# A change to a kernel

A Trainium2 kernel in raw Bass. Each change is traced through the code before it is run; then its result is given, and at the end why.

## The inputs

From the reference program:

~~~python
D_MODEL = 1024
BATCH = 1
SEQ = 512
DEPTH = 2
N_A_LAYERS = DEPTH // 2
N_B_LAYERS = DEPTH - N_A_LAYERS
FOX_HEADS = 16
FOX_HEAD_DIM = D_MODEL // FOX_HEADS
FOX_WIDTH = FOX_HEADS * FOX_HEAD_DIM
FOX_IN_COLS = 3 * FOX_WIDTH + FOX_HEADS
MLA_HEADS = 8
QK_NOPE_DIM = 128
QK_ROPE_DIM = 64
V_HEAD_DIM = 128
Q_LORA_RANK = 384
KV_LORA_RANK = 256
ROPE_BASE = 10000.0
D_FF = 4 * D_MODEL
Q_BLOCK = 128
EPS = 1e-6
DEPTH_2 = 1
N_BRANCH = 4
MIX = D_MODEL // 4
ML_HEADS = 4
ML_DH = MIX // ML_HEADS
ML_CHUNK = 64
GLA_HEADS = 4
GLA_DH = MIX // GLA_HEADS
GLA_RANK = 16
GLA_TAU = 16.0
GLA_CHUNK = 16
CONF_WIDTH = 31
SC_WIDTH = 3
FFN_WIDTH = 3
FFN_HIDDEN = ((8 * D_MODEL // 3 + 255) // 256) * 256
IN_WIDTH = sum(w for _, w in IN_SPLITS)
_drawn_inputs = setup_inputs
def setup_inputs(seed=0):
    out = dict(first_inputs(seed))
    for name, value in second_inputs(seed + 1).items():
        if name != "x":
            out[name + "_2"] = value
    return out
def setup_inputs(seed=0):
    import zlib
    import numpy as np
    out = dict(_drawn_inputs(seed))
    spreads = {}
    factors = {'norm_mix_g': 3.139,
     'kv_norm_g': 8.0,
     'mla_kv_a_norm_g': 7.94,
     'mla_q_a_norm_g': 8.0,
     'tm_post_g_2': 3.706,
     'cm_pre_g_2': 2.943,
     'cm_post_g_2': 4.022,
     'ml_i_bias_2': 64.0,
     'ml_f_bias_2': 51.592,
     'ml_norm_g_2': 8.0,
     'gla_a_bias_2': 6.506,
     'gla_norm_g_2': 8.0,
     'conf_dw_b_2': 8.0,
     'conf_ln_g_2': 8.0,
     'conf_ln_b_2': 44.5,
     'conf_out_b_2': 30.17,
     'merge_gate_b_2': 8.0}
    for name, (base, spread) in spreads.items():
        noise = np.random.default_rng([zlib.crc32(name.encode()), seed]).standard_normal(out[name].shape)
        drawn = base * np.exp(spread * noise) if base else spread * noise
        out[name] = __import__('jax').numpy.asarray(drawn.astype(out[name].dtype))
    for name, factor in factors.items():
        out[name] = (out[name] * factor).astype(out[name].dtype)
    return out
~~~

## The kernel

This version passes the check below. Parts that the changes do not touch are left out, as marked.

~~~python
from contextlib import ExitStack
import numpy as np
import concourse.bass as bass
from concourse import mybir
F32 = mybir.dt.float32
F32R = mybir.dt.float32r
BF16 = mybir.dt.bfloat16
I32 = mybir.dt.int32
ACT = mybir.ActivationFunctionType
ALU = mybir.AluOpType
AX_X = mybir.AxisListType.X
P = 128
T = 512
D = 1024
KT = D // P
PANEL = KT * P
QB = T // P
EPS = 1e-6
BIG = 1e30
FOX_HEADS = 16
FOX_DH = D // FOX_HEADS
# ... lines 22 to 29 left out
QKT = Q_RANK // P
# ... lines 31 to 36 left out
HEADS = 4
DH = MIX // HEADS
GLA_RANK = 16
GLA_TAU = 16.0
GLA_CHUNK = 32
# ... lines 42 to 60 left out
PANEL0, at = {}, 0
# ... lines 62 to 71 left out
LAST = 4
HALVES = [slice(h * T // 2, (h + 1) * T // 2) for h in range(2)]
FF_ORDER = (("u", 0), ("u", 1), ("d", 0), ("u", 2), ("d", 1), ("u", 3), ("d", 2), ("d", 3))
FFN2_ORDER = (("u", 0), ("u", 1), ("d", 0), ("u", 2), ("d", 1), ("d", 2))
VEC_COLS = (
    ("mix_g0", KT), ("mix_g1", KT), ("ff_g0", KT), ("ff_g1", KT), ("kv_g", KT), ("final_g", KT),
    ("kva_g", KVKT), ("qa_g", QKT), ("ada_b", 6 * KT), ("tm_pre_g", KT), ("tm_post_g", KT),
# ... lines 79 to 85 stand in the diff
    VEC[_name] = at
    at += _n
# ... lines 88 to 94 left out
def lay_out(i):
# ... lines 96 to 100 left out
        for part in range(3):
# ... lines 102 to 112 left out
    s.append(panels(np.concatenate([w, swapped], axis=1)))
# ... lines 114 to 124 left out
    at = 8 * MIX + 2 * HEADS
# ... lines 126 to 135 left out
    for part in (conf, sc, ml, gla):
# ... lines 137 to 141 left out
    for j in range(KT):
        cols = slice(j * P, (j + 1) * P)
# ... lines 144 to 146 left out
        s.append(one_panel(np.concatenate(branch, axis=0)))
    up, down = f["ffn_w_up_2"][0], f["ffn_w_down_2"][0]
    first = np.cumsum((0,) + FFN2_CHUNKS)
    s.append(panels(f["w_o_2"][0]))
    begun = EARLY_W // 2
    out["wearly"] = np.concatenate(
        [one_panel(up[:, (p % 2) * HID + p // 2 * P:(p % 2) * HID + (p // 2 + 1) * P]).reshape(P, PANEL) for p in range(EARLY_W)],
        axis=1)
# ... lines 155 to 181 left out
        put(name, x)
    v[0:FOX_HEADS, VEC["fox_bf"]] = f["fox_b_f"][0]
# ... lines 184 to 190 stand in the diff
    out["ident"] = np.eye(P, dtype=np.float32)
# ... lines 192 to 197 stand in the diff
    out["chunk_start"] = np.tile((np.arange(T) % GLA_CHUNK != 0).astype(np.float32), (P, 1))
    inv = 1.0 / (ROPE_BASE ** (np.arange(0, ROPE, 2, dtype=np.float32) / np.float32(ROPE)))
    ang = np.arange(T, dtype=np.float32)[:, None] * inv[None, :].astype(np.float32)
    cos, sin = np.cos(ang).T.astype(np.float32), np.sin(ang).T.astype(np.float32)
    out["rope"] = np.concatenate([cos, cos, -sin, sin], axis=0)
    sel = np.zeros((HEADS, HEADS * P), np.float32)
# ... lines 204 to 207 left out
class Steps:
    def __init__(self, sem):
        self.sem, self.count, self.moved = sem, 0, 0
    def mark(self, ins):
        ins.then_inc(self.sem, 1)
        self.count += 1
        return self.moved + self.count
# ... lines 215 to 221 left out
def program(nc, d, out, crow):
    with ExitStack() as ctx:
        def sb(name, shape, dt=F32):
            return ctx.enter_context(nc.sbuf_tensor(name, shape, dt))
        def sem(name):
            return ctx.enter_context(nc.semaphore(name))
# ... lines 228 to 237 left out
        ident = sb("ident", [P, P])
        mask_q = sb("mask_q", [P, P])
        ident_b, mask_b = sb("ident_b", [P, P], BF16), sb("mask_b", [P, P], BF16)
        mean_sq = sb("mean_sq", [P, P])
        small = sb("small", [P, 64])
# ... lines 243 to 245 left out
        bank = [ctx.enter_context(nc.psum_tensor(f"bank{i}", [P, T], F32)) for i in range(8)]
        acc = bank[0:2]
        s_bank = bank[2:5]
        t_bank = bank[5:7]
        c_bank = bank[7]
        def ar(i, n=1):
            return arena[:, i:i + n, :].rearrange("p a t -> p (a t)")
        def col(name, k=0):
            return vec[:, VEC[name] + k:VEC[name] + k + 1]
        rstd, ssum = ar(0), ar(2)
        sq = [ar(3), ar(4)]
        eps = col("eps")
# ... lines 258 to 291 left out
        sq_g, ssum_g, rstd_f = [ar(12), ar(13)], ar(14), ar(31)
# ... lines 293 to 334 left out
        def gate_at(j, m, b):
            return early_gate[BRANCHES * j + b] if isinstance(j, int) and j < 2 else gate[m][b]
# ... lines 337 to 346 stand in the diff
        narrow_hi, narrow_lo = ([e[1][:, h * PANEL // 2:(h + 1) * PANEL // 2] for h in range(2)] for e in (early_hi, early_lo))
        up_bank = acc + s_bank[0:2]
        last_bank = acc + s_bank[0:2]
        last_hi, last_lo = ([b[0][:, 2 * p:2 * p + 2, :].rearrange("p a t -> p (a t)") for p in range(LAST - 2)] + [w[0], w[1]]
# ... lines 351 to 353 left out
        rmin, rsum, rinv = small[:, 0:8], small[:, 8:16], small[:, 16:24]
        P_AT = [P * i * (i + 1) // 2 for i in range(QB)]
# ... lines 356 to 365 left out
        mm_done, acc_free = sem("mm_done"), sem("acc_free")
        prep_hi, prep_lo = sem("prep_hi"), sem("prep_lo")
        norm_sum, norm_rstd, root_ln = sem("norm_sum"), sem("norm_rstd"), sem("root_ln")
        f_mm, f_abs, f_ln, f_cum = (sem(n) for n in ("f_mm", "f_abs", "f_ln", "f_cum"))
        crow_out, ones_set = sem("crow_out"), sem("ones_set")
# ... lines 371 to 384 left out
        u_out, u_sum, xu_sum, mix_mean = (sem(n) for n in ("u_out", "u_sum", "xu_sum", "mix_mean"))
        x_sq, x_sum, res_sq, res_sum, gain_step = (sem(n) for n in ("x_sq", "x_sum", "res_sq", "res_sum", "gain_step"))
# ... lines 387 to 403 left out
        gu_ready, gu_read, g_state, g_out = (sem(n) for n in ("gu_ready", "gu_read", "g_state", "g_out"))
# ... lines 405 to 411 stand in the diff
        N_CONST2 = 6
        TILES = {name: n for name, n in RUNS}
        TILES["mla"], TILES["merge"] = 4 * MLA_HEADS, 2 * BRANCHES * KT
        TILE0, before = {}, 0
        for name, _ in RUNS:
            TILE0[name] = before
            before += TILES[name]
        FREE0 = dict(TILE0, w_o=TILE0["mix_in"], ffn2=TILE0["mix_in"] + KT)
# ... lines 420 to 422 left out
        PREP0 = {"fox": 0, "ff_a": KT, "mla": 2 * KT, "cq": 3 * KT, "ckv": 3 * KT + QKT,
# ... lines 424 to 427 left out
        NORM = {"fox": 0, "ff_a": 1, "mla": 2, "cq": 3, "ckv": 4, "ff_b": 5, "x2": 6,
                "final": 7, "mix_y": 8, "cm": 9, "ffn_y": 10}
        HID0 = {"ff_a": 0, "ff_b": FF_CHUNKS * KT, "ffn2": 2 * FF_CHUNKS * KT}
        HID_AT = [sum(FFN2_CHUNKS[:c]) for c in range(len(FFN2_CHUNKS))]
        FFN2_STEPS, first = [], 0
# ... lines 433 to 442 left out
        def _(sp):
# ... lines 444 to 496 left out
            for k in range(0, KT, 2):
                sp.wait_ge(x_done, 3 * KT + k + 1)
                sp.dma_start(out[:, k * T + T // 2:(k + 1) * T], x[:, k, HALVES[1]]).then_inc(out_done, 16)
            sp.wait_ge(out_done, 16 * 2 * KT)
        @block.gpsimd
        def _(pool):
            pool.memset(fz[1], 1.0).then_inc(ones_set, 1)
            pool.memset(mean_sq[:], 1.0 / D).then_inc(ones_set, 1)
            pool.wait_ge(ones_set, 2)
# ... lines 506 to 508 left out
            def rows(p, m):
                for h in range(2):
                    pool.dma_start(c_row[m][h], crow[bass.ds(2 * p + h, 1), 0, :].to_broadcast([P, T])).then_inc(crow_in[m], 16)
            rows(0, 0)
            rows(1, 1)
            with pool.Fori(1, FOX_PAIRS // 2) as pp:
                for m in range(2):
                    pool.wait_ge(row_min, 12 * pp + (6 * m - 6))
                    rows(2 * pp + m, m)
            pool.wait_ge(ctx_lo, FOX_PAIRS)
            pool.dma_start(ada_c, d["cvec"].to_broadcast([P, D])).then_inc(ada_cin, 16)
# ... lines 520 to 525 stand in the diff
                pool.dma_start(dst, d[name]).then_inc(const2_in, 16)
            pool.memset(zeros, 0.0).then_inc(pads_set, 1)
            for _, _, run in VT_RUNS[0] + VT_RUNS[1]:
# ... lines 529 to 534 left out
            for w in gla_w:
                pool.memset(w, 0.0).then_inc(gw_set, 1)
# ... lines 537 to 544 stand in the diff
                for k in range(n):
                    if before_k is not None:
                        before_k(k)
                    c = at + k * step
                    whi, wlo = w_hi[slot][:, c:c + width], w_lo[slot][:, c:c + width]
                    nc.tensor.matmul(dst, whi, rhs_hi(k), start=(k == 0), stop=False)
# ... lines 551 to 556 stand in the diff
                if not (isinstance(t, int) and t < 2):
                    pe.wait_ge(acc_free, t - 1)
            def tile(g, t, slot, buf, n=KT, before_k=None, free=None):
                panel_ready(g)
                bank_free(t if free is None else free)
                products(acc[slot][:], slot, n, lambda k: b_hi[buf][:, k, :],
                         lambda k: b_lo[buf][:, k, :], 0, P, before_k=before_k).then_inc(mm_done, 1)
            def begin(run, p, buf, k0, k1):
# ... lines 565 to 567 left out
                for k in range(k0, k1):
# ... lines 569 to 573 left out
                    last = nc.tensor.matmul(dst, wlo, b_hi[buf][:, k, :], start=False, stop=(k == KT - 1),
                                            skip_group_check=True)
# ... lines 576 to 589 left out
            def ready_k(base):
                return lambda k: pe.wait_ge(prep_lo, base + k + 1)
            def sum_squares(norm, prepared, squares=ssum):
                pe.wait_ge(prep_lo, prepared)
                if norm == "fox":
                    pe.wait_ge(ones_set, 2)
                else:
                    pe.wait_ge(norm_rstd, NORM[norm])
                    pe.wait_ge(ctx_lo, CTX0["mla"] + (MLA_HEADS if NORM[norm] >= NORM["ff_b"] else 0))
                nc.tensor.matmul(c_bank[:], mean_sq[:], squares, start=True, stop=True).then_inc(norm_sum, 1)
            def logits(n, m):
                for u, rows in enumerate(((3,), (2,), (1, 0))):
                    if not (isinstance(n, int) and n == 0):
                        pe.wait_ge(p_exp, 3 * n + (u - 2))
                    for qb in rows:
# ... lines 605 to 608 left out
                        nc.tensor.matmul(dst, qa[m][0][:, q], ka[m][0][:, 0:w], start=(qb != 0), stop=False,
                                         skip_group_check=True)
                        nc.tensor.matmul(dst, qa[m][1][:, q], k_rope[:, 0:w], start=False, stop=False,
                                         skip_group_check=True)
# ... lines 613 to 673 left out
            def pair_context(a, vm, c_end):
                pe.wait_ge(t_free, c_end)
                for kb in range(QB):
                    w = T - P * kb
                    for h in range(2):
                        rows = slice(FOX_DH * h, FOX_DH * (h + 1))
                        last = nc.tensor.matmul(c_bank[rows, P * kb:T],
                                                v_tok[vm][:, P * kb + FOX_DH * h:P * kb + FOX_DH * (h + 1)],
                                                probs_t[h][:, T_AT[kb]:T_AT[kb] + w], start=(kb == 0), stop=(kb == QB - 1),
                                                skip_group_check=True)
# ... lines 684 to 690 left out
            def fox_step(pp, m, attend=True, late=True, start=False):
# ... lines 692 to 694 left out
                if start:
                    def ready(k):
# ... lines 697 to 700 left out
                        pe.wait_ge(prep_lo, k + 1)
# ... lines 702 to 711 left out
                if attend:
                    pe.wait_ge(acc_free, 3 * p - 1)
# ... lines 714 to 723 left out
                    pair_logits(p - 1, o, 2)
# ... lines 725 to 730 stand in the diff
            with pe.Fori(1, FOX_PAIRS // 2) as pp:
# ... lines 732 to 735 left out
            pe.wait_ge(acc_free, 3 * FOX_PAIRS - 1)
# ... lines 737 to 778 left out
            def mla_step(h, m, project=True, attend=True, late=True):
# ... lines 780 to 795 left out
                if attend:
                    pe.wait_ge(acc_free, t - 1)
# ... lines 798 to 810 left out
            pe.wait_ge(norm_rstd, NORM["ckv"] + 1)
# ... lines 812 to 818 left out
            pe.wait_ge(acc_free, TILE0["mla_out"] - 1)
# ... lines 820 to 830 left out
                begin("mla_out", p, 0, MLA_HEADS - 1, MLA_HEADS)
# ... lines 832 to 838 stand in the diff
                half, w, n = f // (KT // 2), slice(f * P, (f + 1) * P), slice(f % (KT // 2) * P, (f % (KT // 2) + 1) * P)
                pe.wait_ge(h_hi, f + 1)
                for dst, hi, lo in ((s_bank[2], narrow_hi[half][:, n], narrow_lo[half][:, n]),
                                    (acc[0], early_hi[0][:, w], early_lo[0][:, w])):
                    nc.tensor.matmul(dst[:], hi, b_hi[0][:, f, :], start=(f == 0), stop=False, skip_group_check=True)
                    nc.tensor.matmul(dst[:], lo, b_hi[0][:, f, :], start=False, stop=False, skip_group_check=True)
                pe.wait_ge(h_lo, f + 1)
                last = nc.tensor.matmul(s_bank[2][:], narrow_hi[half][:, n], b_lo[0][:, f, :], start=False, stop=(f == KT - 1),
                                        skip_group_check=True)
                if f % (KT // 2) == KT // 2 - 1:
                    last.then_inc(mm_done, 1)
                last = nc.tensor.matmul(acc[0][:], early_hi[0][:, w], b_lo[0][:, f, :], start=False, stop=(f == KT - 1),
                                        skip_group_check=True)
# ... lines 852 to 889 left out
            def key_queries(h):
                c, rows = h // 2, slice(DH * (h % 2), DH * (h % 2 + 1))
# ... lines 892 to 1011 left out
            def chunk_outputs(c):
# ... lines 1013 to 1016 left out
                for blk in range(QB):
                    w = slice(P * blk, P * (blk + 1))
                    for m in range(2):
                        rows = slice(DH * m, DH * (m + 1))
                        nc.tensor.matmul(c_bank[rows, w], gla_vt[c][:, P * blk + DH * m:P * blk + DH * (m + 1)],
                                         gla_w[m][:, w], start=(blk == 0), stop=False, skip_group_check=True)
                for i in range(1, CHUNKS):
                    w = slice(GLA_CHUNK * i, GLA_CHUNK * (i + 1))
                    for m in range(2):
                        rows = slice(DH * m, DH * (m + 1))
# ... lines 1027 to 1072 left out
            branch_tiles(KT - 1, 1)
            pe.wait_ge(branch_read, BRANCHES * (KT - 1) + 1)
# ... lines 1075 to 1099 stand in the diff
                bank_free(f0 + 1)
                def two(p, f):
                    w = slice(f * P, (f + 1) * P)
                    nc.tensor.matmul(up_bank[p][:], early_hi[p][:, w], b_hi[0][:, f, :], start=(f == 0), stop=False,
                                     skip_group_check=True)
                    nc.tensor.matmul(up_bank[p][:], early_lo[p][:, w], b_hi[0][:, f, :], start=False, stop=False,
                                     skip_group_check=True)
                def third(p, f):
                    ins = nc.tensor.matmul(up_bank[p][:], early_hi[p][:, f * P:(f + 1) * P], b_lo[0][:, f, :], start=False,
                                           stop=(f == KT - 1), skip_group_check=True)
                    if f == KT - 1:
                        ins.then_inc(mm_done, 1)
# ... lines 1112 to 1123 left out
                for s in range(2):
                    panel_ready(g0 + EARLY_W + s)
                    pe.wait_ge(acc_free, f0 + s + 1)
                    products(acc[s][:], s, KT, lambda k: b_hi[0][:, k, :], lambda k: b_lo[0][:, k, :], 0, P).then_inc(mm_done, 1)
# ... lines 1128 to 1139 left out
            def last_tile(p, h, lead=None):
# ... lines 1141 to 1147 left out
                at = HALVES[h]
                for k in range(n):
                    if lead is not None and k == n // 2 + 1:
                        lead()
                    w = slice(k * P, (k + 1) * P)
                    dst, hi, lo = last_bank[p][:, at], b_hi[1 + c % 2][:, k, at], b_lo[1 + c % 2][:, k, at]
                    nc.tensor.matmul(dst, last_hi[p][:, w], hi, start=(k == 0), stop=False)
                    nc.tensor.matmul(dst, last_hi[p][:, w], lo, start=False, stop=False)
# ... lines 1156 to 1162 stand in the diff
                nc.tensor.matmul(c_bank[:, at], mean_sq[:], ssum[:, at], start=True, stop=False)
                pe.wait_ge(half_sq, LAST * (h + 1))
                nc.tensor.matmul(c_bank[:, at], mean_sq[:], sq[(LAST - 1) % 2][:, at], start=False, stop=True)\
                    .then_inc(norm_sum, 1)
            for p in range(LAST):
                last_tile(p, 0)
            for p in range(LAST):
# ... lines 1170 to 1172 left out
        def _(act):
            def split(half, slot, width, used, to=None):
# ... lines 1175 to 1178 left out
                nc.scalar.activation(to, w_raw[slot][:, 0:width], ACT.Copy).then_inc(w_hi_done, 1)
# ... lines 1180 to 1209 left out
            def prepare(np, src, tile_free, k, s, gain, dst, width=D):
                if tile_free is not None:
                    act.wait_ge(acc_free, tile_free)
                if not (isinstance(np, int) and np < 2):
                    act.wait_ge(prep_lo, np - 1)
                for buf, at, g in zip(dst[0], dst[1], gain):
                    g_col = vec[:, bass.ds(k + VEC[g], 1)]
                    act.activation(b_hi[buf][:, bass.ds(k + at, 1), :].rearrange("p a t -> p (a t)"), src, ACT.Copy,
                                   scale=g_col)
                act.activation(sq[s], src, ACT.Square, scale=(D / width) ** 0.5).then_inc(prep_hi, 1)
            def x_tile(k):
                return x[:, bass.ds(k, 1), :].rearrange("p a t -> p (a t)")
# ... lines 1222 to 1233 stand in the diff
                load_x(act, i)
            ready_root()
            act.wait_ge(gain_in, 16)
            for k in range(KT):
                if k % (KT // X_PARTS) == 0:
                    act.wait_ge(x_in[k // (KT // X_PARTS)], 16)
                act.activation(b_hi[0][:, k, :], x[:, k, :], ACT.Copy, scale=col("mix_g0", k)).then_inc(prep_hi, 1)
                if k == 0:
                    act.wait_ge(w_first, 16)
                    act.activation(w_hi[0][:, 0:PANEL // 2], w_raw[0][:, 0:PANEL // 2], ACT.Copy).then_inc(first_hi, 1)
                if k == 1:
                    act.wait_ge(w_in[0], 16)
                    act.activation(w_hi[0][:, PANEL // 2:PANEL], w_raw[0][:, PANEL // 2:PANEL], ACT.Copy).then_inc(w_hi_done, 1)
            act.wait_ge(vec_in, 16)
            act.wait_ge(const_in, 16 * N_CONST)
            act.activation(ws_hi, ws_raw, ACT.Copy).then_inc(ws_hi_done, 1)
            for k in range(KT):
                if k >= 2:
                    act.wait_ge(start_sum, k - 1)
                act.activation(sq[k % 2], x[:, k, :], ACT.Square).then_inc(start_sq, 1)
# ... lines 1254 to 1257 left out
            def exponentials(n, m):
                for u, rows in enumerate(((3,), (2,), (1, 0))):
                    act.wait_ge(row_min, 3 * n + (u + 1))
                    for qb in rows:
# ... lines 1262 to 1264 left out
                        last = act.activation(probs[m][:, P_AT[qb]:P_AT[qb] + w], s_bank[u][:, at:at + w], ACT.Exp,
                                              bias=rmin[:, c:c + 1], scale=-1.0, accum_out=rsum[:, c:c + 1])
# ... lines 1267 to 1437 left out
            def squares_of(norm, src, ready, count):
                def mid(j, s):
                    act.wait_ge(prep_lo, j + (PREP0[norm] - 1))
                    act.wait_ge(ready, j + (count + 1))
                    act.activation(sq[s], src(j), ACT.Square).then_inc(prep_hi, 1)
                return mid
            def y_tile(j):
                return arena[:, bass.ds(j + y_at, 1), :].rearrange("p a t -> p (a t)")
            def last_b(j, s):
                act.wait_ge(prep_lo, j + (PREP0["final"] - 1))
# ... lines 1448 to 1453 stand in the diff
            for s in range(2):
# ... lines 1455 to 1461 stand in the diff
                act.activation(b_hi[0][:, k, :], mod_t[k % 4], ACT.Identity, bias=mod[:, shift * KT + k:shift * KT + k + 1])\
# ... lines 1463 to 1465 left out
            def read(i, dst, func, scale=1.0):
                act.wait_ge(mm_done, t0 + i + 1)
                act.activation(dst, acc[i % 2][:], func, scale=scale).then_inc(mix_free, 1)
            def narrow():
                act.wait_ge(mm_done, t0 + 2)
                f, i = slice(F_ROW, F_ROW + HEADS), slice(I_ROW, I_ROW + HEADS)
                act.activation(row_z, s_bank[2][f, :], ACT.Identity, bias=col("ml_bf")[f, :])
                act.activation(row_u, s_bank[2][i, :], ACT.Identity, bias=col("ml_bi")[i, :])
                act.activation(gla_a, s_bank[2][A_ROW:A_ROW + GLA_RANK, :], ACT.Copy).then_inc(rows_in, 1)
            def log_sigmoid(rows, one, ready, done):
                for i, s in enumerate(rows):
                    act.wait_ge(ready, i + 1)
                    act.activation(s, s, ACT.Exp, scale=-1.0).then_inc(done, 1)
                for i, s in enumerate(rows):
                    act.wait_ge(done, i + 1)
                    act.activation(s, s, ACT.Ln, bias=one).then_inc(done, 1)
            one = col("one")
# ... lines 1483 to 1488 left out
            def conf_squares():
                for i in range(2):
                    act.wait_ge(ln_dev, i + 1)
                    act.activation(ml_v[i], conf_u[i], ACT.Square, scale=(D / MIX) ** 0.5).then_inc(ln_sq, 1)
# ... lines 1493 to 1651 left out
            def gate_of(j, m, b):
# ... lines 1653 to 1657 left out
                act.activation(gate_at(j, m, b), bank[:], ACT.Sigmoid,
                               bias=vec[:, bass.ds(j + (VEC["gate_b"] + b * KT), 1)]).then_inc(gate_done, 1)
# ... lines 1660 to 1665 left out
            def x_squares(k, m):
                if not (isinstance(k, int) and k < 2):
                    act.wait_ge(res_sum, k - 1)
# ... lines 1669 to 1691 left out
            def mixed(j):
                s, gain = j % 2, mod[:, 2 * KT + j:2 * KT + j + 1]
                act.wait_ge(prep_lo, j + (PREP0["mix_y"] - 1))
                act.wait_ge(mm_done, j + (TILE0["w_o"] + 1))
                act.activation(sq[s], acc[s][:], ACT.Square).then_inc(prep_hi, 1)
                act.activation(ar(y_at + j), acc[s][:], ACT.Copy, scale=gain).then_inc(u_out, 1)
                if j >= 2:
                    act.wait_ge(u_sum, j - 1)
                act.activation(sq_u[s], acc[s][:], ACT.Square, scale=gain).then_inc(acc_free, 1)
# ... lines 1701 to 1709 stand in the diff
            merged_high(KT - 1, 1)
            for k in range(KT - 2, KT):
# ... lines 1712 to 1728 left out
            mixed(6)
# ... lines 1730 to 1744 stand in the diff
                    act.preload_act_table_set("silu_and_others")
            lead0 = lead1 = nothing
            for what, c, first in FFN2_STEPS:
                n, f0 = FFN2_CHUNKS[c], FREE0["ffn2"] + first
                hid_buf, hid0 = b_hi[1 + c % 2], HID0["ffn2"] + HID_AT[c]
                half0, t0 = (PANEL0["ffn2"] + first) // 2, TILE0["ffn2"] + first
                if what == "u":
                    def tap(j, is_v, t0=t0, hid_j=hid0 - HID0["ffn2"], last=2 * HID_T, bank=acc):
# ... lines 1753 to 1756 left out
                        act.activation(hid_v if is_v else hid_a, bank[is_v][:], ACT.Copy,
                                       scale=vec[:, bass.ds(j + w_at, 1)]).then_inc(tap_last, 1)
                    def gate_hidden(j, f0=f0, hid_j=HID_AT[c]):
                        act.wait_ge(acc_free, 2 * j + (f0 + 1))
# ... lines 1761 to 1832 left out
        def _(dve):
            steps = Steps(dve_step)
            def own(ins):
                dve.wait_ge(dve_step, steps.mark(ins))
# ... lines 1837 to 1890 left out
            def root_set(norm):
                dve.wait_ge(norm_rstd, NORM[norm] + 1)
# ... lines 1893 to 1951 left out
                own(dve.tensor_scalar(z, s, col("fox_bf")[0:FOX_HEADS, :], None, ALU.add))
# ... lines 1953 to 2172 left out
            def add_squares(norm):
                def post(j, s):
                    dve.wait_ge(prep_hi, j + (PREP0[norm] + 1))
                    dve.wait_ge(prep_lo, j + PREP0[norm])
                    dve.tensor_tensor(ssum, ssum, sq[s], ALU.add).then_inc(prep_lo, 1)
# ... lines 2178 to 2180 left out
            def sum_weighted(j, s):
                dve.wait_ge(prep_hi, j + (PREP0["final"] + 1))
                dve.wait_ge(prep_lo, j + PREP0["final"])
                dve.tensor_tensor(ssum_g, ssum_g, sq_g[s], ALU.add).then_inc(prep_lo, 1)
            def sum_plain(j, s):
                dve.wait_ge(x_sq, j + 1)
                dve.wait_ge(x_sum, j + 2)
                dve.tensor_tensor(ssum, ssum, sq[s], ALU.add).then_inc(x_sum, 1)
            def add_both(j, s):
                sum_weighted(j, s)
                sum_plain(j, s)
            evac, post = ffn("ff_b", (0, 2), out_b, post_b, "ff_b", add_both, None)
            half0, t0 = PANEL0["mix_in"] // 2, TILE0["mix_in"]
            post(KT - 2, 0)
# ... lines 2195 to 2204 stand in the diff
                dve.scalar_tensor_tensor(mod_t[k % 4], x[:, k, :], mod[:, scale * KT + k:scale * KT + k + 1], row, ALU.mult, ALU.mult)\
                   .then_inc(h_tmp, 1)
            def low_part(n0, k, shift):
                dve.wait_ge(h_hi, n0 + k + 1)
# ... lines 2209 to 2218 stand in the diff
                dve.wait_ge(rows_in, 1)
                dve.scalar_tensor_tensor(row_b, row_z, -1.0, row_z, ALU.mult, ALU.max).then_inc(row_abs, 1)
            def gate_sums():
                dve.wait_ge(row_ln, 2)
                own(dve.scalar_tensor_tensor(row_z, row_z, 0.0, row_b, ALU.min, ALU.subtract))
                own(dve.tensor_tensor_scan(row_b, row_z, row_z, 0.0, ALU.add, ALU.min))
# ... lines 2225 to 2240 left out
            def short(i):
# ... lines 2242 to 2246 left out
                for tap in range(1, SC_W):
                    ins = dve.scalar_tensor_tensor(sc_u[i], sc_pad[:, at + tap:at + tap + T], col("sc_w", 2 * tap + i),
# ... lines 2249 to 2251 left out
                ins.then_inc(conv_done, 1)
# ... lines 2253 to 2414 left out
            def branches(j, m):
                for b in range(BRANCHES):
# ... lines 2417 to 2420 left out
                    if b == 2:
                        bias = vec[:, bass.ds(j + VEC["conf_out_b"], 1)]
                        ins = dve.scalar_tensor_tensor(g, branch_bank[b][:], bias, g, ALU.add, ALU.mult)
                    else:
                        ins = dve.tensor_tensor(g, branch_bank[b][:], g, ALU.mult)
# ... lines 2426 to 2436 left out
            def merged_low(j, m):
                dve.wait_ge(merge_hi, j + 1)
                dve.tensor_tensor(b_tile(b_lo[2], j), merged[m], b_tile(b_hi[2], j).bitcast(F32), ALU.subtract)\
                   .then_inc(merge_lo, 1)
            def x_sums(k, m):
                dve.wait_ge(res_sq, k + 1)
                if isinstance(k, int) and k == 0:
                    dve.tensor_copy(ssum_x, sq_x[m]).then_inc(res_sum, 1)
                else:
                    dve.wait_ge(res_sum, k)
                    dve.tensor_tensor(ssum_x, ssum_x, sq_x[m], ALU.add).then_inc(res_sum, 1)
# ... lines 2448 to 2470 left out
            def keep(t0):
                def evac(j, s):
                    dve.wait_ge(mm_done, j + (t0 + 1))
                    dve.tensor_copy(y_tile(j), acc[s][:]).then_inc(acc_free, 1)
                return evac
            def mixed_sums(j):
# ... lines 2477 to 2490 stand in the diff
                into(ssum_xu, x_u).then_inc(xu_sum, 1)
# ... lines 2492 to 2516 left out
            mixed_sums(6)
# ... lines 2518 to 2530 stand in the diff
                return steps.mark(dve.tensor_tensor(ar(y_at + k), ar(y_at + k), row_s[:], ALU.mult))
            def x_new(k):
                dve.wait_ge(dve_step, to_add[k])
                dve.tensor_tensor(x[:, k, :], x[:, k, :], ar(y_at + k), ALU.add).then_inc(x_done, 1)
# ... lines 2535 to 2544 stand in the diff
                    to_add[k + 2] = added(k + 2)
# ... lines 2546 to 2550 left out
            for what, c, first in FFN2_STEPS:
                n, f0 = FFN2_CHUNKS[c], FREE0["ffn2"] + first
                half0, t0 = (PANEL0["ffn2"] + first) // 2, TILE0["ffn2"] + first
                if what == "u":
                    def taps(j, is_v, f0=f0, hid_j=HID_AT[c], bank=acc):
                        dst = hid_v if is_v else hid_a
                        dve.wait_ge(tap_last, 2 * j + (2 * hid_j + is_v + 1))
                        for tap in (1, 0):
                            back = FFN_W - 1 - tap
                            w = vec[:, bass.ds(j + (VEC["ffn_w"] + tap * 2 * HID_T + is_v * HID_T + hid_j), 1)]
                            ins = dve.scalar_tensor_tensor(dst[:, back:T], bank[is_v][:, 0:T - back], w, dst[:, back:T],
# ... lines 2562 to 2564 left out
                        ins.then_inc(acc_free, 1)
                    def product(j, f0=f0, hid_j=HID_AT[c]):
                        dve.wait_ge(hid_silu, j + (hid_j + 1))
                        dve.wait_ge(acc_free, 2 * j + (f0 + 2))
# ... lines 2569 to 2686 left out
~~~

## The check

Each version is built for the chip and then run in the instruction-level simulator with its race detector on. The run must end, and the outputs must be finite and agree with the reference within bounds. A version can fail by a data race, a semaphore race, a deadlock, NaN or inf, wrong values, a read of memory that it has not written, or a refusal by the build. The simulator fills memory that was never written with NaN and refuses most reads of bytes that still belong to an earlier tile.

## Change 1, to the kernel above

~~~diff
--- before.py
+++ after.py
@@ -79,7 +79,7 @@
     ("cm_pre_g", KT), ("cm_post_g", KT), ("ml_g", 2), ("gla_g", 2), ("conf_w", 2 * CONF_W),
     ("conf_b", 2), ("ln_g", 2), ("ln_b", 2), ("conf_out_b", KT), ("sc_w", 2 * SC_W),
     ("gate_b", BRANCHES * KT), ("ffn_w", FFN_W * 2 * HID_T), ("gla_b", 2),
-    ("fox_bf", 1), ("ml_bi", 1), ("ml_bf", 1), ("eps", 1), ("eps2", 1), ("one", 1),
+    ("fox_bf", 1), ("ml_bi", 1), ("ml_bf", 1), ("eps", 1), ("one", 1), ("eps_q", 1), ("eps2_q", 1),
 )
 VEC, at = {}, 0
 for _name, _n in VEC_COLS:
@@ -184,7 +184,8 @@
     v[I_ROW:I_ROW + HEADS, VEC["ml_bi"]] = f["ml_i_bias_2"][0]
     v[F_ROW:F_ROW + HEADS, VEC["ml_bf"]] = f["ml_f_bias_2"][0]
     v[:, VEC["eps"]] = EPS
-    v[:, VEC["eps2"]] = EPS * EPS
+    v[:, VEC["eps_q"]] = EPS / D
+    v[:, VEC["eps2_q"]] = EPS * EPS / D
     v[:, VEC["one"]] = 1.0
     out["vecs"] = v
     r = np.arange(P)
@@ -192,6 +193,7 @@
     out["mask_q"] = np.where(r[None, :] > r[:, None], BIG, 0.0).astype(np.float32)
     out["mask_low"] = (r[:, None] > r[None, :]).astype(np.int32)
     out["fold"] = (r[:, None] % 64 == r[None, :] % 64).astype(np.float32)
+    out["quarters"] = np.repeat(r[:, None] // (P // QB) == np.arange(QB)[None, :], P, axis=1).astype(np.float32) / D
     out["halves"] = ((r[:, None] // DH == r[None, :] // DH) / DH).astype(np.float32)
     same = r[:, None] // GLA_CHUNK == r[None, :] // GLA_CHUNK
     out["mask_gla"] = (same & (r[:, None] <= r[None, :])).astype(np.int32)
@@ -337,10 +339,12 @@
         y_at = 16
         sq_u, sq_x, x_u = [ar(24), ar(25)], [ar(26), ar(27)], ar(7)
         ssum_u, ssum_xu, ssum_x = ar(28), ar(29), ar(30)
-        mean_yy, mean_uu, mean_xu, mean_xx = (b[:, 0:QB] for b in (c_bank, acc[1], acc[0], t_bank[0]))
-        tok_s, tok_m, tok_cm = (small[:, QB * i:QB * (i + 1)] for i in range(3))
-        ones, diag = ar(5)[:, 0:P], [ar(12), ar(13)]
+        QUARTER = P // QB
+        quarters = ar(1)
+        mean_yy, mean_uu, mean_xu, mean_xx = (b[:, 0:P] for b in (c_bank, t_bank[0], s_bank[0], s_bank[1]))
+        tok_s, tok_m, tok_cm = (ar(12)[:, P * i:P * (i + 1)] for i in range(3))
         row_s, row_cm = t_bank[1], s_bank[2]
+        tok_x2, mean_x2, row_x2 = ar(30)[:, 0:P], c_bank[:, 0:P], t_bank[1]
         early_raw = [ar(8 + 2 * p, 2) for p in range(EARLY_W)]
         early_hi, early_lo = ([b[1][:, 2 * p:2 * p + 2, :].rearrange("p a t -> p (a t)") for p in range(EARLY_W)]
                               for b in (b_hi, b_lo))
@@ -405,7 +409,7 @@
         gate_early, gate_done, branch_read, merge_out, merge_hi, merge_lo = (
             sem(n) for n in ("gate_early", "gate_done", "branch_read", "merge_out", "merge_hi", "merge_lo"))
         early_in, early_hi_done, early_lo_done = sem("early_in"), sem("early_hi_done"), sem("early_lo_done")
-        ones_done, diag_done, row_done = sem("ones_done"), sem("diag_done"), sem("row_done")
+        quarters_in, row_done, xu_last = sem("quarters_in"), sem("row_done"), sem("xu_last")
         y_half, half_sq, half_sum = sem("y_half"), sem("half_sq"), sem("half_sum")
         tap_last, hid_silu, hid_out, hid_hi = (sem(n) for n in ("tap_last", "hid_silu", "hid_out", "hid_hi"))
         N_CONST = 3
@@ -520,6 +524,7 @@
             pool.wait_ge(ada_done, 6 * KT)
             pool.dma_start(rope, d["rope"]).then_inc(rope_in, 16)
             pool.dma_start(fold_t[:, 0:P], d["fold"]).then_inc(rope_in, 16)
+            pool.dma_start(quarters, d["quarters"]).then_inc(quarters_in, 16)
             pool.wait_ge(hid_lo, HID0["ffn2"])
             for dst, name in ((halves, "halves"), (mask_low[:], "mask_low"), (gla_a2, "gla_a2"), (chunk_start, "chunk_start"),
                               (sel, "sel"), (mask_gla[:], "mask_gla")):
@@ -537,8 +542,7 @@
             for p in range(EARLY_W):
                 pool.wait_ge(merge_out, KT - 1 + p // 2)
                 pool.dma_start(early_raw[p], d["wearly"][:, p * PANEL:(p + 1) * PANEL]).then_inc(early_in, 16)
-            pool.wait_ge(merge_lo, KT - 1)
-            pool.memset(ones, 1.0).then_inc(ones_done, 1)
+            pool.dma_start(quarters, d["quarters"]).then_inc(quarters_in, 16)
         @block.tensor
         def _(pe):
             def products(dst, slot, n, rhs_hi, rhs_lo, at, step, width=P, before_k=None):
@@ -551,6 +555,21 @@
                     nc.tensor.matmul(dst, whi, rhs_lo(k), start=False, stop=False)
                     last = nc.tensor.matmul(dst, wlo, rhs_hi(k), start=False, stop=(k == n - 1))
                 return last
+            def keep_warm(n, dst):
+                for _ in range(n):
+                    nc.tensor.matmul(dst[:, 0:P], mean_sq[:], mean_sq[:], start=True, stop=True)
+            def quarter_sums(dst, src, first=True, last=True):
+                for q in range(QB):
+                    rows = slice(QUARTER * q, QUARTER * (q + 1))
+                    ins = nc.tensor.matmul(dst[rows, :], mean_sq[:, 0:QUARTER], src[:, P * q:P * (q + 1)], start=first,
+                                           stop=last, skip_group_check=True)
+                return ins
+            def to_rows(dst, tok):
+                for q in range(QB):
+                    cols = slice(P * q, P * (q + 1))
+                    ins = nc.tensor.matmul(dst[:, cols], quarters[:, cols], tok, start=(q == 0), stop=True,
+                                           skip_group_check=True)
+                return ins
             def panel_ready(g):
                 pe.wait_ge(w_lo_done, g + 1)
             def bank_free(t):
@@ -725,6 +744,8 @@
                 fox_tile(3 * p + 2, m)
                 if attend:
                     turn_pair(p - 1, o, ((0, 0), (0, 1)), c + 5 if late else 1, m)
+            pe.wait_ge(ones_set, 2)
+            keep_warm(21, c_bank)
             fox_step(0, 0, attend=False, late=False, start=True)
             pe.wait_ge(norm_rstd, 1)
             fox_step(0, 1, late=False)
@@ -832,7 +853,16 @@
             begin("mla_out", 3, 0, 0, KT)
             segment("mla_out", 0, KT, 0, begun=True)
             ffn("ff_b", 1, (0, 2), "ff_b")
-            sum_squares("x2", PREP0["final"] + KT, ssum_g)
+            keep_warm(6, s_bank[2])
+            pe.wait_ge(prep_lo, PREP0["final"] + KT - 1)
+            quarter_sums(mean_x2, ssum_g, last=False)
+            pe.wait_ge(prep_hi, PREP0["final"] + KT)
+            quarter_sums(mean_x2, sq_g[(KT - 1) % 2], first=False).then_inc(norm_sum, 1)
+            keep_warm(3, s_bank[2])
+            pe.wait_ge(norm_rstd, NORM["x2"] + 1)
+            pe.wait_ge(quarters_in, 16)
+            to_rows(row_x2, tok_x2).then_inc(row_done, 1)
+            keep_warm(6, s_bank[2])
             g0 = PANEL0["mix_in"]
             panel_ready(g0 + 2)
             for f in range(KT):
@@ -1075,25 +1105,27 @@
             for j in range(KT):
                 tile(PANEL0["w_o"] + j, TILE0["w_o"] + j, j % 2, 2,
                      before_k=(lambda k: pe.wait_ge(merge_lo, k + 1)) if j == 0 else None, free=FREE0["w_o"] + j)
-            def token_means(dst, src, first=True, more=False):
-                for b in range(QB):
-                    ins = nc.tensor.matmul(dst[:, b:b + 1], src[:, b * P:(b + 1) * P], mean_sq[:, 0:1],
-                                           start=first and b == 0, stop=not more, skip_group_check=True)
-                return ins
+            pe.wait_ge(res_sum, KT)
+            quarter_sums(mean_xx, ssum_x).then_inc(mix_mean, 1)
             pe.wait_ge(prep_lo, PREP0["mix_y"] + KT - 1)
-            token_means(mean_yy, ssum, more=True)
+            quarter_sums(mean_yy, ssum, last=False)
+            pe.wait_ge(u_sum, KT - 1)
+            quarter_sums(mean_uu, ssum_u, last=False)
+            pe.wait_ge(xu_sum, KT - 1)
+            quarter_sums(mean_xu, ssum_xu, last=False)
             pe.wait_ge(prep_hi, PREP0["mix_y"] + KT)
-            token_means(mean_yy, sq[(KT - 1) % 2], first=False).then_inc(norm_sum, 1)
-            for sums, dst, src in ((u_sum, mean_uu, ssum_u), (xu_sum, mean_xu, ssum_xu), (res_sum, mean_xx, ssum_x)):
-                pe.wait_ge(sums, KT)
-                token_means(dst, src).then_inc(mix_mean, 1)
-            pe.wait_ge(ones_done, 1)
-            for i, row in enumerate((row_s, row_cm)):
-                for b in range(QB):
-                    pe.wait_ge(diag_done, QB * i + b + 1)
-                    ins = nc.tensor.matmul(row[:, b * P:(b + 1) * P], ones, diag[i][:, b * P:(b + 1) * P], start=(b == 0),
-                                           stop=True, skip_group_check=True)
-                ins.then_inc(row_done, 1)
+            quarter_sums(mean_yy, sq[(KT - 1) % 2], first=False).then_inc(norm_sum, 1)
+            pe.wait_ge(acc_free, FREE0["w_o"] + KT)
+            quarter_sums(mean_uu, sq_u[(KT - 1) % 2], first=False).then_inc(mix_mean, 1)
+            pe.wait_ge(xu_last, 1)
+            quarter_sums(mean_xu, x_u, first=False).then_inc(mix_mean, 1)
+            pe.wait_ge(norm_rstd, NORM["mix_y"] + 1)
+            pe.wait_ge(quarters_in, 32)
+            to_rows(row_s, tok_s).then_inc(row_done, 1)
+            keep_warm(4, up_bank[0])
+            pe.wait_ge(norm_rstd, NORM["cm"] + 1)
+            to_rows(row_cm, tok_cm).then_inc(row_done, 1)
+            keep_warm(6, up_bank[0])
             def first_hidden():
                 g0, f0 = PANEL0["ffn2"], FREE0["ffn2"]
                 pe.wait_ge(early_lo_done, EARLY_W)
@@ -1156,7 +1188,6 @@
                     ins = nc.tensor.matmul(dst, last_lo[p][:, w], hi, start=False, stop=(k == n - 1))
                 ins.then_inc(mm_done, 1)
             def last_sum(h):
-                at = HALVES[h]
                 pe.wait_ge(half_sum, (LAST - 1) * (h + 1))
                 if h == 0:
                     pe.wait_ge(norm_rstd, NORM["ffn_y"])
@@ -1222,12 +1253,15 @@
             def prepare_x(norm, t0, gain, dst):
                 return lambda j, s: prepare(j + PREP0[norm], x_tile(j), j + (t0 + 1), j, s, gain, dst)
             roots = Steps(root_ln)
-            def inverse_root(dst, mean, bias, done):
-                act.wait_ge(root_ln, roots.mark(act.activation(dst, mean, ACT.Ln, bias=bias)))
+            def inverse_root(dst, mean, bias, done, scale=1.0):
+                act.wait_ge(root_ln, roots.mark(act.activation(dst, mean, ACT.Ln, bias=bias, scale=scale)))
                 act.activation(dst, dst, ACT.Exp, scale=-0.5).then_inc(done, 1)
             def root(norm, dst=rstd, bias=eps):
                 act.wait_ge(norm_sum, NORM[norm] + 1)
                 inverse_root(dst, c_bank[:], bias, norm_rstd)
+            def quarter_root(norm, dst, mean, bias=col("eps_q")):
+                act.wait_ge(norm_sum, norm + 1)
+                inverse_root(dst, mean, bias, norm_rstd, QUARTER ** -2)
             def ready_root():
                 act.preload_act_table_set("natural_log_exp_and_others")
             for i in range(X_PARTS):
@@ -1448,6 +1482,8 @@
                 act.wait_ge(x_sum, j + 1)
                 act.wait_ge(acc_free, j + (TILE0["ff_b"] + 7 * KT + 1))
                 act.activation(sq_g[s], x_tile(j), ACT.Square, scale=final_w[:, bass.ds(j, 1)]).then_inc(prep_hi, 1)
+                if isinstance(j, int) and j == KT - 1:
+                    quarter_root(NORM["x2"], tok_x2, mean_x2, col("eps2_q"))
                 act.activation(sq[s], x_tile(j), ACT.Square).then_inc(x_sq, 1)
             before = ffn("ff_b", (0, 2), out_b, "ff_b", last_b)
             half0, t0 = PANEL0["mix_in"] // 2, TILE0["mix_in"]
@@ -1455,7 +1491,6 @@
                 split(half0, s, PANEL // 2, None, narrow_hi[s])
             before(KT - 1, 1)
             split(half0 + 1, 0, PANEL, None, early_hi[0])
-            root("x2", rstd, col("eps2"))
             act.wait_ge(mod_ready, 1)
             def shifted(n0, k, shift):
                 act.wait_ge(h_tmp, n0 + k + 1)
@@ -1701,9 +1736,6 @@
             def early_split(p):
                 act.wait_ge(early_in, 16 * EARLY_W)
                 act.activation(early_hi[p], early_raw[p], ACT.Copy).then_inc(early_hi_done, 1)
-            def to_diagonal(i, tok):
-                for b in range(QB):
-                    act.activation(diag[i][:, b * P:(b + 1) * P], ident[:], ACT.Copy, scale=tok[:, b:b + 1]).then_inc(diag_done, 1)
             t0 = TILE0["w_o"]
             up0 = PANEL0["ffn2"] // 2
             w_o_split(1, t0)
@@ -1730,15 +1762,9 @@
             split(up0 + 2, 0, PANEL, t0 + 7)
             mixed(7)
             act.wait_ge(early_lo_done, EARLY_W)
-            act.wait_ge(norm_sum, NORM["mix_y"] + 1)
-            inverse_root(tok_s, mean_yy, eps, norm_rstd)
-            act.wait_ge(norm_rstd, NORM["mix_y"] + 1)
-            to_diagonal(0, tok_s)
+            quarter_root(NORM["mix_y"], tok_s, mean_yy)
+            quarter_root(NORM["cm"], tok_cm, tok_m)
             split(up0 + 2, 1, PANEL, t0 + 8)
-            act.wait_ge(norm_sum, NORM["cm"] + 1)
-            inverse_root(tok_cm, tok_m, eps, norm_rstd)
-            act.wait_ge(norm_rstd, NORM["cm"] + 1)
-            to_diagonal(1, tok_cm)
             for k in range(KT):
                 shifted(KT, k, 3)
                 if k == 2:
@@ -2195,10 +2221,9 @@
             for s in range(2):
                 split(half0, s, PANEL // 2, (narrow_lo[s], narrow_hi[s]))
             evac(KT - 1, 1)
-            sum_weighted(KT - 1, 1)
-            sum_plain(KT - 1, 1)
             split(half0 + 1, 0, early=(early_lo[0], early_hi[0]))
-            root_set("x2")
+            dve.wait_ge(row_done, 1)
+            dve.sem_inc(prep_lo, 1)
             def normed(n0, k, scale, row):
                 if n0 + k >= 4:
                     dve.wait_ge(h_lo, n0 + k - 3)
@@ -2209,10 +2234,11 @@
                 dve.scalar_tensor_tensor(b_lo[0][:, k, :], mod_t[k % 4], mod[:, shift * KT + k:shift * KT + k + 1],
                                          b_hi[0][:, k, :].bitcast(F32), ALU.add, ALU.subtract).then_inc(h_lo, 1)
             for k in range(2):
-                normed(0, k, 1, rstd)
+                normed(0, k, 1, row_x2[:])
+            sum_plain(KT - 1, 1)
             for k in range(KT):
                 if k + 2 < KT:
-                    normed(0, k + 2, 1, rstd)
+                    normed(0, k + 2, 1, row_x2[:])
                 low_part(0, k, 0)
             split(half0 + 1, 1)
             def head_gates():
@@ -2477,14 +2503,18 @@
                 s = j % 2
                 def into(sums, src):
                     return dve.tensor_tensor(sums, sums, src, ALU.add) if j else dve.tensor_copy(sums, src)
-                dve.wait_ge(prep_hi, j + (PREP0["mix_y"] + 1))
                 if j < KT - 1:
+                    dve.wait_ge(prep_hi, j + (PREP0["mix_y"] + 1))
                     dve.wait_ge(prep_lo, j + PREP0["mix_y"])
                     into(ssum, sq[s]).then_inc(prep_lo, 1)
                 dve.wait_ge(u_out, j + 1)
                 if j:
                     dve.wait_ge(xu_sum, j)
-                product = steps.mark(dve.tensor_tensor(x_u, x[:, j, :], ar(y_at + j), ALU.mult))
+                product = dve.tensor_tensor(x_u, x[:, j, :], ar(y_at + j), ALU.mult)
+                if j == KT - 1:
+                    product.then_inc(xu_last, 1)
+                    return
+                product = steps.mark(product)
                 dve.wait_ge(acc_free, j + (FREE0["w_o"] + 1))
                 into(ssum_u, sq_u[s]).then_inc(u_sum, 1)
                 dve.wait_ge(dve_step, product)
@@ -2518,13 +2548,13 @@
             split(up0 + 2, 0)
             mixed_sums(7)
             root_set("mix_y")
-            dve.wait_ge(mix_mean, 1)
-            dve.tensor_tensor(tok_m, mean_uu, tok_s, ALU.mult).then_inc(prep_lo, 1)
+            part = 1.0 / QUARTER
             dve.wait_ge(mix_mean, 2)
+            dve.scalar_tensor_tensor(tok_m, mean_uu, part, tok_s, ALU.mult, ALU.mult).then_inc(prep_lo, 1)
+            dve.wait_ge(mix_mean, 3)
             dve.wait_ge(prep_lo, PREP0["mix_y"] + KT)
             own(dve.scalar_tensor_tensor(tok_m, mean_xu, 2.0, tok_m, ALU.mult, ALU.add))
-            own(dve.tensor_tensor(tok_m, tok_m, tok_s, ALU.mult))
-            dve.wait_ge(mix_mean, 3)
+            own(dve.scalar_tensor_tensor(tok_m, tok_m, part, tok_s, ALU.mult, ALU.mult))
             own(dve.tensor_tensor(tok_m, mean_xx, tok_m, ALU.add))
             dve.tensor_scalar(tok_m, tok_m, 0.0, None, ALU.max).then_inc(norm_sum, 1)
             def added(k):
@@ -2535,10 +2565,10 @@
             def normed_new(k):
                 dve.wait_ge(x_done, KT + k + 1)
                 normed(KT, k, 4, row_cm[:])
-            dve.wait_ge(row_done, 1)
+            dve.wait_ge(row_done, 2)
             to_add = {k: added(k) for k in range(2)}
             x_new(0)
-            dve.wait_ge(row_done, 2)
+            dve.wait_ge(row_done, 3)
             for k in range(KT):
                 normed_new(k)
                 if k + 2 < KT:
~~~

### Trace

1. The diff, in order.
- VEC_COLS and `lay_out`: `eps2` goes, `eps_q` and `eps2_q` come, and the input `quarters` is added.
- Names: `quarters` is ar(1). The means become `[:, 0:P]` of c_bank, t_bank[0], s_bank[0] and s_bank[1]. Tokens sit in ar(12), and `tok_x2` in ar(30).
- Semaphores: `quarters_in`, `xu_last` come; `ones_done`, `diag_done` go.
- Pool: two DMAs of `quarters`; the `ones` memset goes.
- PE: helpers `keep_warm`, `quarter_sums`, `to_rows`; new x2 and mix tails; `at = HALVES[h]` is deleted from `last_sum`.
- ACT: `quarter_root` replaces root("x2") and both diagonals.
- DVE: x2 uses `row_x2`, `sem_inc(prep_lo, 1)` replaces the last weighted sum, `sum_plain(KT-1)` moves, `mixed_sums(7)` is shortened, token arithmetic is rescaled, and row_done waits rise by one.

2. Is the scaling right? `quarter_sums` puts the mean of token 128q+j in rows 32q..32q+31, column j. `quarter_root` uses scale 32**-2 = 1/1024 and bias EPS/1024, giving tok = 32·rstd. `quarters` is 1/1024 on 32 rows, so `to_rows` gives 32·(1/1024)·32·rstd = rstd. In the cm path, uu·(1/32)·tok_s = uu·r; adding 2·xu, multiplying by tok_s/32 and adding xx gives xx + 2r·xu + r²·uu. The algebra is right.

3. Do the written-bits serve this? Each q in `quarter_sums` lands in its own 32-partition quadrant, and the Trainium skill (PSUM) makes the clear per bank and quadrant, so four starts do not disturb each other. `last=False` then `first=False` accumulates on the same columns. `to_rows` starts only at q=0, and the disjoint columns of q=1..3 find clear bits and overwrite.

4. x2 handshake. PE waits prep_lo at PREP0["final"]+7, which `post(KT - 2, 0)` supplies, then prep_hi at +8, which ACT's `sq_g` square supplies just before `quarter_root`. norm_sum reaches 7, ACT raises norm_rstd to 7, PE runs `to_rows`, and row_done is 1. DVE then supplies the eighth prep_lo. The seventh increment is behind PE's wait, so the sequencer increment is ordered after it. DVE's early_lo split waits for an ACT split that follows `before(KT - 1, 1)`; ACT there needs PE and increments that DVE makes before that early_lo split. No cycle. `sum_plain(KT - 1, 1)` waits x_sq from ACT, which does not wait for `row_x2`.

5. Was a wait lost with `sum_squares("x2")`? It held norm_rstd and ctx_lo before overwriting c_bank. The ff_b evacuation behind prep_lo uses the ff_b root, so the earlier reader should be ordered through DVE; the body is left out. The owners of ar(1) and ar(30) in that period are left out too.

6. mix tail. res_sum 8 gives mix_mean 1, mean_uu gives 2, mean_xu gives 3; DVE waits 2 then 3 and reads mean_xx after both. u_sum and xu_sum stop at 7, matching KT-1. The eighth terms are sq_u[1], behind acc_free FREE0+8, and x_u, behind xu_last. prep_lo's eighth increment is the first tok_m instruction, and norm_sum's tenth is the clamp. norm_rstd 9 and 10 match. row_done goes 2 and 3, as DVE waits.

7. Is ar(12) free? ACT waits early_lo_done at EARLY_W before tok_s, so early_raw has been consumed. Banks s_bank[0] and s_bank[1] are in `up_bank`, but `first_hidden` follows PE's wait for norm_rstd of cm, which follows DVE's reads. `keep_warm` on up_bank[0] follows the full acc_free count. The second `quarters` DMA is queued behind the pool's merge_out waits and read at quarters_in 32.

8. The start: `keep_warm(21, c_bank)` reads mean_sq after ones_set 2, so initialised data is read. c_bank then restarts under PE order.

9. The deleted line. `last_sum(h)` now runs: wait half_sum, possibly wait norm_rstd, then
`nc.tensor.matmul(c_bank[:, at], mean_sq[:], ssum[:, at], start=True, stop=False)`.
Is `at` bound another way? `last_tile` has `at = HALVES[h]`, but that is local to a different function. `products` has it as a parameter, again local. The visible outer binding is the module's `VEC, at = {}, 0` with `at += _n`. Python finds that integer, so there is no NameError. An enclosing binding in the omitted lines cannot be excluded, but it would have to change with h to be right.

10. The integer. Columns: 48 for six gains, 5 for kva/qa, 48 ada_b, 32 for tm and cm, 4 for ml/gla gains, 62 conf_w, 6, 8, 6 sc_w, 32 gate_b, then ffn_w with HID 2816: 3·44 = 132, 2 for gla_b, 7 singles. Total 392, inside 512, unless an omitted module line rebinds it. Both h=0 and h=1 therefore address the one column 392 of c_bank, ssum and sq. Columns 0:256 and 256:512 of the final mean are never formed, apart from that column.

11. What does the ffn_y root read? Its half of c_bank. Columns 0:128 hold mean_yy from the mix tail. The others hold whatever an earlier user left; the last one printed for columns 128:512 is `chunk_outputs`, whose GLA values are signed. The root applies Ln with a bias of about 1e-6 and no clamp. Ln of a negative number is NaN, and Exp keeps it NaN; this scales the FFN output added to x. If omitted users left only positive data the result would be finite but wrong. The operand `c_bank[:, at]` has lost its free dimension, so a refusal by the builder is a lesser possibility.

12. Might the wrong column race first? Column 392 lies in half 1 and is read at h=0. DVE's half-1 sums depend on half-1 tiles, and `last_sum(0)` probably runs as `lead` inside such a tile, before its mm_done. The call is left out, so a race is possible but not shown.

13. The reworked norms close in scale and counts. The certain fault is the `at` deletion: the final FFN norm takes its inverse root from stale PSUM, with signed leftovers. The forecast is NaN, with wrong finite values next and a build refusal after that.

Verdict before the run: it produces NaN or inf (chance of passing: 5 in 100).

### Result

The version was refused by the build.

~~~text
AssertionError: ap=AP(tensor=PSumTensorHandle(name='bank7', shape=VecI64([128, 512]), dtype=dt.float32, base_partition=0, manual_sbuf_range=None, manual_base_name=None, donated_from=None), offset=80, ap=[[512, 128]], const_val=None, runtime_checks=(), dep_tracking_offset=None)
  line 1201, in _: last_tile(p, 1, (lambda: last_sum(0)) if p == 0 else None)
  line 1183, in last_tile: lead()
  line 1201, in <lambda>: last_tile(p, 1, (lambda: last_sum(0)) if p == 0 else None)
  line 1194, in last_sum: nc.tensor.matmul(c_bank[:, at], mean_sq[:], ssum[:, at], start=True, stop=False)
~~~

## Trying a fix

Step 9 found the deleted `at = HALVES[h]`; step 11 named refusal a possibility. The message's `bank7` operand is `c_bank[:, at]`: offset=80 and ap=[[512, 128]] show an integer, 80 rather than step 10's 392, and no free dimension. `last_sum` needs its half's slice.

~~~diff
--- before.py
+++ after.py
@@ -1189,4 +1189,5 @@
                 ins.then_inc(mm_done, 1)
             def last_sum(h):
+                at = HALVES[h]
                 pe.wait_ge(half_sum, (LAST - 1) * (h + 1))
                 if h == 0:
~~~

With the local slice back, both products of `last_sum` name 256 columns of their own half, as in the passing kernel, and the build gets past the message. The patch adds no wait and no storage. The remaining risk is a second fault that the refusal hid: the owners of ar(1), ar(12) and ar(30) and the readers of the reused banks stand partly in left-out lines. The printed counts and scales close, so a pass is likely. Chance of passing: 86 in 100.

The patched version passed the check.

The run confirms that the lost local slice was the only fault that kept this version from passing the check; the patched version was not run on a chip. The patch cures the fault for the check: both halves of the final mean are formed again. It adds no wait, and of the change it gives up only the deletion. Writing `HALVES[h]` into the operands of `last_sum` would serve too. The other hunks passed together; none is proven alone.

## Why change 1 failed

The deciding rule is that an integer index drops a dimension, where a slice keeps it. A matmul operand in `c_bank` that has only its partition dimension left is refused at the build. The refusal comes from the message; the exact test of the assertion is not printed. Before the change the local assignment in `last_sum` hid every outer `at` from its matmuls and kept the free dimension.

On a chip. The build refuses this version, so no program exists and nothing reaches a chip.

The trace in hindsight. Step 9 reached the deleted line, but steps 11 and 13 ranked the outcome wrongly. Step 11 called refusal "a lesser possibility" and followed stale PSUM values through the root, as if the instruction would be built. The printed matmuls write ranges such as `c_bank[:]` or `dst[:, cols]`. A matmul output without its free dimension is met at the build, before any value exists, so refusal should have ranked first.

Step 10 is false as to the value that the matmul used: the count adds up for VEC_COLS, but the message shows another integer, so another binding was likely in force, in a line left out. Step 9's "Python finds that integer", said of the `VEC, at` binding, falls for the same reason, though its caution about omitted bindings was sound. Step 12's suspected race rests on step 10's column and falls with it. The NaN path of step 11 was never run, and the patched version has the slice, so it does not have that fault.

To carry over. When a change deletes a local assignment in a nested helper, resolve every remaining use to its outer binding and compare the resulting type and operand rank. An integer in place of a slice drops a dimension and can be refused at build before any wrong value arises.
